# A change to a kernel

A Trainium2 kernel in Tile. Each change is traced through the code before it is run; then its result is given, and at the end why.

## The inputs

From the reference program:

~~~python
D_MODEL = 1024
BATCH = 1
SEQ = 1024
DEPTH = 1
DEC_BATCH = 1
DEC_SEQ = 32
PAST_LEN = 1024
CHUNK = 64
D_ATT = D_MODEL // 2
D_SSM = D_MODEL // 2
D_MIX = D_ATT + D_SSM
N_HEADS = D_ATT // 64
HEAD_DIM = 64
SSM_GROUP = 16
N_SSM_GROUPS = D_SSM // SSM_GROUP
STATE_DIM = 64
Q_BLOCK = 128
EPS = 1e-6
D_IN = 4 * D_ATT + 2 * D_SSM
kernel_name = 'hymba_s5_stickbreaking_stream_step'
~~~

The reference program's inputs, by name, type and shape:

~~~text
x_prompt: float32 [1, 1024, 1024]
x_sample: float32 [1, 32, 1024]
cache_k: float32 [1, 1, 1024, 8, 64]
cache_v: float32 [1, 1, 1024, 8, 64]
state_ssm_re: float32 [1, 1, 32, 64]
state_ssm_im: float32 [1, 1, 32, 64]
ln_g: float32 [1, 1024]
w_in: float32 [1, 1024, 3072]
ssm_a_re: float32 [1, 32, 64]
ssm_a_im: float32 [1, 32, 64]
ssm_log_dt: float32 [1, 32]
ssm_b_re: float32 [1, 32, 64, 16]
ssm_b_im: float32 [1, 32, 64, 16]
ssm_c_re: float32 [1, 32, 16, 64]
ssm_c_im: float32 [1, 32, 16, 64]
ssm_d: float32 [1, 512]
w_glu: float32 [1, 512, 512]
b_glu: float32 [1, 512]
g_att: float32 [1, 512]
g_ssm: float32 [1, 512]
w_out: float32 [1, 1024, 1024]
final_g: float32 [1024]
~~~

## The kernel

This version passes the check below. Parts that the changes do not touch are left out, as marked.

~~~python
import math
from contextlib import ExitStack
import concourse.bass as bass
import concourse.tile as tile
from concourse import mybir
from concourse._compat import with_exitstack
F32 = mybir.dt.float32
F32R = mybir.dt.float32r
BF = mybir.dt.bfloat16
I32 = mybir.dt.int32
AF = mybir.ActivationFunctionType
OP = mybir.AluOpType
D = 1024
TP = 1024
TS = 32
T = TP + TS
H = 8
KT = D // 128
EPS = 1e-6
TC = [(0, 256), (256, 384), (640, 416)]
NM = 416
NCH = 133
# ... lines 23 to 28 stand in the diff
PREP = [('w', 1, slice(0, 1, None)), ('x', 1), ('w', 0, slice(1, 3, None)), ('w', 1, slice(1, 3, None)), ('x', 2), ('n', 0), ('p', 3), ('x', 3), ('n', 1), ('w', 0, slice(3, 5, None)), ('p', 3), ('x', 4), ('n', 2), ('w', 1, slice(3, 5, None)), ('p', 4), ('x', 5), ('n', 3), ('w', 0, slice(5, 8, None)), ('p', 5), ('x', 6), ('n', 4), ('w', 1, slice(5, 8, None)), ('x', 7), ('n', 5), ('l', 4), ('l', 5), ('p', 60), ('n', 6), ('n', 7)]
BACK = 1000.0
PST = 34
TMB = 2
WDVE = 8
OY = 2000.0
OZ = 3000.0
PUT = 1
SL = 0.0
MAGIC = 12582912.0
TURN = 6.2831845
NEG = -1e30
CW = 1057
RATIO = (2.15, 1.2, 1.35, 0.9, 1.8, 0.7, 1.55, 0.95)
LAG = 2
GRP = 1
NWT = 4
HB = 0.0
MORE = {274: 2000, 268: -500, 119: -1000, 144: -500, 150: 1000, 206: -1500, 322: 500, 329: -1000, 17: 2000, 15: -500, 151: 1500, 131: 500, 125: -1500, 209: 1000, 118: -1000, 114: 1000, 112: 500, 190: -1500, 194: 500}
GPW = (128, 256, 384, 512, 640, 896, 1024)
ST = 2
DY = 1800.0
WY = 500.0
WSTEP = {(1, 1): 0, (2, 1): 256, (2, 5): 512}
DEC = [(2, 1, 3), (3, 0, 1)]
EARLY = (0,)
LATE = ()
ORDER = [f"{n}{m}" for n in "us" for m in range(4)] + [f"g{p}" for p in EARLY] + ["q0", "k0", "v0"] + [f"g{p}" for p in LATE]
for _p in range(1, 5):
    ORDER += ["v1"] if _p == 1 else []
    ORDER += [] if _p - 1 in EARLY + LATE else [f"g{_p - 1}"]
    ORDER += [f"v{_p}"] if 1 < _p < 4 else []
    ORDER += [f"q{_p}", f"k{_p}"] if _p < 4 else []
class Clock:
    NAMES = {"tensor": "PE", "vector": "DVE", "scalar": "ACT", "gpsimd": "POOL", "sync": "SP"}
    def __init__(self, nc):
        self.nc, self.t, self.w, self.a = nc, dict.fromkeys(self.NAMES.values(), 0.0), {}, {}
        self.free, self.bufs, self.size = {}, {}, {}
        self.dma, self.lock = 0.0, (0.0, 0.0)
        self.psum = set()
        for n, e in self.NAMES.items():
            setattr(self, n, Timed(self, getattr(nc, n), e))
    def cost(self, e, f, n, out, ins, args):
        if e == "PE":
            if f == "transpose":
                return 109.0
            if ins[1].dtype == F32:
                return max(1.77 * n, 100.0)
            return 0.4414 * n + 6
        if e == "ACT":
            return 180 + 0.83 * n
        if f == "memset":
            return 80 + 0.9 * n
        if e == "POOL":
            return 2000.0 if OP.pow in args else 180 + 1.8 * n
        if f == "tensor_tensor_scan":
            return 80 + 2.09 * n
        if f in ("tensor_scalar", "tensor_copy"):
            return 90 + 0.55 * n
        return (150 if f == "scalar_tensor_tensor" else 80) + 1.04 * n
    @staticmethod
    def span(a):
        row, at = divmod(a.offset, a.ap[0][0]) if a.ap[0][0] else (0, a.offset)
        lo = hi = at
        for st, c in a.ap[1:]:
            lo, hi = lo + min(0, st * (c - 1)), hi + max(0, st * (c - 1))
        return a.tensor.name, lo, hi + 1, row, row + a.ap[0][1]
    @staticmethod
    def last(d, n, lo, hi, r0, r1):
        return max((x[4] for x in d.get(n, ()) if x[0] < hi and lo < x[1] and x[2] < r1 and r0 < x[3]), default=0.0)
    @staticmethod
    def note(d, n, lo, hi, r0, r1, t):
        d[n] = [x for x in d.get(n, ()) if not (lo <= x[0] and x[1] <= hi and r0 <= x[2] and x[3] <= r1
                                                and x[4] <= t)] + [(lo, hi, r0, r1, t)]
    def run(self, e, f, args, kw):
        aps = [a for a in list(args) + list(kw.values()) if hasattr(a, "tensor")]
        out, ins = aps[0], aps[1:]
        size = lambda a: math.prod(c for _, c in a.ap[1:])
        o, i = self.span(out), [self.span(a) for a in ins]
        start = max([self.t[e]] + [self.last(self.w, *a) for a in i])
# ... lines 109 to 148 left out
class TimedPools:
# ... lines 150 to 153 left out
    def tile_pool(self, name, bufs=1, **kw):
# ... lines 155 to 157 left out
        self.clock, self.pool, self.name, self.bufs = clock, pool, name, bufs
# ... lines 159 to 163 left out
    def tile(self, shape, dtype, name, tag=None, bufs=None, **kw):
        t = self.pool.tile(shape, dtype, name=name, **({} if tag is None else {"tag": tag}),
                           **({} if bufs is None else {"bufs": bufs}), **kw)
        self.clock.buffer((self.name, tag or name), bufs or self.bufs, t.tensor.name if hasattr(t, "tensor") else t.name)
        return t
# ... lines 169 to 180 left out
def hymba_step(ctx, tc, xT, xn, w_in, ln_g, kcT, vc, w_glu, b_glu, w_out, g_att, g_ssm, final_g,
# ... lines 182 to 185 left out
    const = ctx.enter_context(tc.tile_pool(name="const", bufs=1))
    big = ctx.enter_context(tc.tile_pool(name="big", bufs=1))
    wst = ctx.enter_context(tc.tile_pool(name="wst", bufs=2))
    dram = ctx.enter_context(tc.tile_pool(name="dram", bufs=1, space=bass.MemoryType.DRAM))
    psum = ctx.enter_context(tc.tile_pool(name="psum", bufs=1, space=bass.MemoryType.PSUM))
    ctx.enter_context(tc.manual_schedule())
    def pt(tag, n):
        return psum.tile([128, 512], F32, name=tag, tag=tag, bufs=n)
    def p_pj():
        return pt("pj", 2)
    def p_z():
        return pt("z", 2)
    def p_tr():
        return pt("tr", 2)
    def p_pv():
        return pt("pv", 2)
    def act(out, in_, f=AF.Copy, **kw):
        nc.scalar.activation(out, in_, f, **kw)
    def tt(out, a, b, op, eng=None):
        (eng or nc.vector).tensor_tensor(out, a, b, op)
    def ts(out, a, s1, s2, o1, o2=None, eng=None):
        if o2 is None:
            (eng or nc.vector).tensor_scalar(out, a, s1, None, o1)
        else:
            (eng or nc.vector).tensor_scalar(out, a, s1, s2, o1, o2)
    lng = const.tile([128, KT], F32, name="lng")
    xh = big.tile([128, KT, T], F32R, name="xh")
    xl = big.tile([128, KT, T], F32R, name="xl")
    raw_t, hi_t, lo_t = {}, {}, {}
    NWC = 24
    def w_load(ci):
        r = wst.tile([128, KT // 2, 128], F32, name="w_raw")
        nc.scalar.dma_start(r, w_in[ci // 2][:, KT // 2 * (ci % 2):KT // 2 * (ci % 2 + 1)])
        raw_t[ci] = r
    def w_split(ci, eng=None):
        if ci % 2 == 0:
            hi_t[ci // 2] = wst.tile([128, KT, 128], F32R, name="w_hi")
            lo_t[ci // 2] = wst.tile([128, KT, 128], F32R, name="w_lo")
        c = slice(KT // 2 * (ci % 2), KT // 2 * (ci % 2 + 1))
        h, l = hi_t[ci // 2][:, c], lo_t[ci // 2][:, c]
        act(h, raw_t[ci])
        tt(l, raw_t.pop(ci), h, OP.subtract, eng or nc.gpsimd)
    U0, GS0 = 0, 4
    V, QK, GA = [[ORDER.index(f"{a}{p}") for p in range(4)] for a in ("v", "q", "g")]
    ident = const.tile([128, 128], F32, name="ident")
    identb = const.tile([128, 128], BF, name="identb")
    maskb = const.tile([128, 160], BF, name="maskb")
    ones = const.tile([128, 1], F32, name="ones")
    nc.vector.memset(ones, 1.0)
    mhalf = const.tile([128, 1], F32, name="mhalf")
    nc.vector.memset(mhalf, -0.5)
    gatt = const.tile([128, 4], F32, name="gatt")
    gssm = const.tile([128, 4], F32, name="gssm")
    bglu = const.tile([128, 4], F32, name="bglu")
    rsA = const.tile([128, 9], F32, name="rsA")
    rsS = const.tile([128, 9], F32, name="rsS")
    Q = {}
    def open_pair0():
        p0 = ctx.enter_context(tc.tile_pool(name="p0", bufs=1))
        Q["A"] = p0.tile([128, TP], F32R, name="qA")
        Q["K"] = p0.tile([128, TP], F32R, name="kA")
        qB[0] = p0.tile([128, TP], F32R, name="qB0")
        kB[0] = p0.tile([128, TP], F32R, name="kB0")
        Q["KL"] = p0.tile([128, TP], F32R, name="kLA")
        kL[0] = p0.tile([128, TP], F32R, name="kL0")
        nc.gpsimd.memset(Q["KL"][64:128].bitcast(F32), 0.0)
        nc.gpsimd.memset(kL[0][0:64].bitcast(F32), 0.0)
        vS[0] = p0.tile([128, 8, 128], F32, name="vS0")
        Q["BD"] = p0.tile([128, 4, 64], F32, name="BD")
        nc.gpsimd.memset(Q["BD"], 0.0)
        Q["KS"] = p0.tile([128, 4, TS], F32, name="KS")
        Q["p"] = p0
    qB, kB, kL, vS = {}, {}, {}, {}
    kvst = ctx.enter_context(tc.tile_pool(name="kvst", bufs=2))
    ssm_d = dram.tile([128, 4, T], F32, name="ssm_d")
    att_d = dram.tile([128, 4, T], F32, name="att_d")
    gs_d = dram.tile([128, 4, T], F32, name="gs_d")
    tga_d = dram.tile([128, 4, T], F32, name="tga_d")
    yp_d = dram.tile([T, D], F32, name="yp_d")
    vs_d = dram.tile([TS, 4, 128], F32, name="vs_d")
    def rsqrt(out, src, inv_n, t1, t2):
        g = nc.gpsimd
        ts(t1, src, inv_n, EPS, OP.mult, OP.add, g)
        tt(out, t1, mhalf[:t1.shape[0]].to_broadcast(list(t1.shape)), OP.pow, g)
        tt(t2, out, out, OP.mult, g)
# ... lines 271 to 287 stand in the diff
    sa = s2a.enter_context(tc.tile_pool(name="sa", bufs=1))
    pin = sa.tile([128, 3, 16], F32, name="pin")
    mds = [dram.tile([256, 128], F32, name=f"md{i}") for i in range(2)]
    zz = sa.tile([128, 128], F32, name="zz", tag="WT")
    nc.vector.memset(zz, 0.0)
    xTr = xT.rearrange("(k p) t -> p k t", p=128)
    rsx = const.tile([128, T], F32, name="rsx")
    xin = tc.tile_pool(name="xin", bufs=1, side="right")
    xp = xin.__enter__()
    def x_split(k, c=slice(0, T)):
        act(xh[:, k, c], xr[k][:, c], scale=lng[:, k:k + 1])
        nc.vector.scalar_tensor_tensor(xl[:, k, c], xr[k][:, c], lng[:, k:k + 1], xh[:, k, c], OP.mult, OP.subtract)
    def x_load(b):
        m, c = blk(b)
        xq[b] = xp.tile([128, D], F32, name="xq", tag=f"xr{b % KT}")
        nc.sync.dma_start(xq[b][:m], xn[c])
    def x_sq(b):
        m, _ = blk(b)
        nc.scalar.activation(xq[b][:m], xq[b][:m], AF.Square, accum_out=rst[:m, 1, b:b + 1])
    xq = {}
    rsc = const.tile([128, 9], F32, name="rsc")
    rst = const.tile([128, 2, 9], F32, name="rst")
    def x_rs():
        for b in range(9):
            if b == 1:
                x_load(8)
            yield at(xq[b], lead=300.0)
            x_sq(b)
        rsqrt(rsc, rst[:, 1], 1.0 / D, rst[:, 0], rst[:, 1])
        yield at(rsc)
        for i, (t0, n) in enumerate(TC):
            pb = p_tr()
            for b in range(t0 // 128, (t0 + n + 127) // 128):
                m, c = blk(b)
                nc.tensor.matmul(pb[:, c.start - t0:c.stop - t0], rsc[:m, b:b + 1].to_broadcast([m, 128]),
                                 ident[:m, :m], start=True, stop=True)
            act(rsx[:, t0:t0 + n], pb[:, :n])
            done.add(f"rs{i}")
            yield 3 if i == 0 else 1
    def blk(b):
        return min(128, T - 128 * b), slice(128 * b, min(T, 128 * b + 128))
    w01 = [ss.tile([128, KT, 128], F32, name="w01", tag="U", bufs=2) for _ in range(2)]
    def w01_load(c, k, eng=None):
        (eng or nc.sync).dma_start(w01[c][:, k], w_in[c][:, k])
    def w01_split(c, k):
        act(hi_t[c][:, k], w01[c][:, k])
        tt(lo_t[c][:, k], w01[c][:, k], hi_t[c][:, k], OP.subtract)
    P = sa.tile([128, 24, 16], F32, name="P")
    PW = sa.tile([128, 2, 16, 9], F32, name="PW")
    n_p = [0]
    def pv():
        n_p[0] += 1
        return P[:, n_p[0] - 1]
    def stt(out, a, sc, b_, o1, o2):
        nc.vector.scalar_tensor_tensor(out, a, sc, b_, o1, o2)
    def exp_(out, x, t1, t2):
        ts(t1, x, 1.4426950408889634, MAGIC, OP.mult, OP.add)
        yield
        ts(t1, t1, MAGIC, -126.0, OP.subtract, OP.max)
        yield
        ts(t1, t1, 127.0, None, OP.min)
        yield
        stt(t2, t1, -0.693359375, x, OP.mult, OP.add)
        yield
        stt(t2, t1, 2.12194440e-4, t2, OP.mult, OP.add)
        yield
        ts(out, t2, 1.0 / 5040, None, OP.mult)
        yield
        for i in range(6, 0, -1):
            stt(out, out, 1.0 / math.factorial(i), t2, OP.add, OP.mult)
            yield
        ts(t1, t1, 127.0, 8388608.0, OP.add, OP.mult)
        yield
        ki = sa.tile([128, 16], I32, name="ki")
        nc.vector.tensor_copy(ki, t1)
        yield
        stt(out, out, 1.0, ki.bitcast(F32), OP.add, OP.mult)
        yield
    m8, ph, pl, p8 = pv(), pv(), pv(), pv()
    are, aim, ldt = pin[:, 0], pin[:, 1], pin[:, 2]
    dt, mag, ang, fr, fi, w1, w2, w3, phi, den, x1, x2, sn, cs_, ar1 = [pv() for _ in range(15)]
# ... lines 369 to 405 left out
    def some(n):
        for _ in range(n):
            next(pa, None)
    xr = [xp.tile([128, T], F32, name=f"xr{k}") for k in range(KT)]
# ... lines 410 to 413 left out
    act(rsx[:, 0:1], ones)
    warm = p_tr()
    for _ in range(WARM):
        nc.tensor.matmul(warm[:, :128], zz, zz, start=True, stop=True)
    nc.sync.dma_start(lng, ln_g)
    first = slice(0, TC[0][1]), slice(TC[0][1], T)
    nc.sync.dma_start(xr[0][:, first[0]], xTr[:, 0, first[0]])
    w01_load(0, slice(0, 1))
# ... lines 422 to 435 left out
    nc.sync.dma_start(gssm, g_ssm)
# ... lines 437 to 443 left out
    nc.vector.memset(rst[:, 1], 1.0)
    w01_split(0, slice(0, 1))
# ... lines 446 to 460 left out
    tasks, done = [], set()
    now = [0]
    def spawn(g):
        tasks.append([0, g])
    def tick():
        now[0] += 1
        for t in list(tasks):
            while True:
                w = t[0]
                if (w not in done) if isinstance(w, str) else (w() > nc.now()) if callable(w) else (w > now[0]):
# ... lines 471 to 477 left out
    def at(*aps, lead=0.0):
        return lambda: nc.ready(*aps) - lead
# ... lines 480 to 495 left out
    def proj(ci, evac, bank=p_pj, step=None):
        wh, wl = hi_t.pop(ci), lo_t.pop(ci)
        for i, (t0, n) in enumerate(TC):
# ... lines 499 to 513 left out
    def proj_first(evacs, banks):
        ps = [[b() for _ in TC] for b in banks]
        wait = 0
        for c, k in [(0, k) for k in range(LEAD)] + [(c, k - LEAD * c) for k in range(LEAD, KT) for c in range(2)] + \
# ... lines 518 to 522 left out
            for n_, (i, f) in enumerate(mms):
                t0, n = TC[i]
# ... lines 525 to 530 left out
                if c and k == KT - 2 and f < 2:
                    w_split(4 + f, nc.vector)
                    done.add(f'w{f}')
                    if f:
                        w_load(6)
            if k == KT - 1:
                for i, (t0, n) in enumerate(TC):
# ... lines 538 to 540 left out
    def put(dst, src):
        later.append([PUT, lambda: nc.sync.dma_start(dst, src)])
    def scaled(i, t0, n, ps, st):
        o = st.tile([128, NM], F32, name="kv_out")
# ... lines 545 to 549 left out
    def split_q(p, st):
        def evac(i, t0, n, ps):
            m = min(n, TP - t0)
            c = slice(t0, t0 + m)
# ... lines 554 to 559 left out
            if m < n:
                for hh in range(2):
                    r = slice(64 * hh, 64 * hh + 64)
                    act(Q["BD"][r, p, 32 * hh:32 * hh + 32], qo[r, m:n])
        return evac
    def split_k(p, st):
        def evac(i, t0, n, ps):
            m = min(n, TP - t0)
            c = slice(t0, t0 + m)
            ko = scaled(i, t0, n, ps, st)
            put(kT_out[p * 128:(p + 1) * 128, t0:t0 + n], ko[:, :n])
# ... lines 571 to 580 left out
    def split_v(p, st):
        def evac(i, t0, n, ps):
            vo = scaled(i, t0, n, ps, st)
            put(vT_out[p * 128:(p + 1) * 128, t0:t0 + n], vo[:, :n])
            def fin():
                m = min(n, TP - t0)
                nb = m // 128
                pp = p_tr()
                for b in range(nb):
                    nc.tensor.transpose(pp[:, b * 128:(b + 1) * 128], vo[:, b * 128:(b + 1) * 128], ident)
                if m < n:
                    nc.tensor.transpose(pp[0:TS, nb * 128:(nb + 1) * 128], vo[:, m:n], ident)
                b0 = t0 // 128
                act(vS[p % 2][:, b0:b0 + nb], pp[:, :nb * 128].rearrange("p (b c) -> p b c", b=nb))
                if m < n:
                    e = pp[0:TS, nb * 128:(nb + 1) * 128]
                    vn = st.tile([128, NM], F32, name="kv_out")
                    act(vn[0:TS, 0:128], e)
                    put(vs_d[:, p], vn[0:TS, 0:128])
            later.append([5, fin])
        return evac
    def silu(i, t0, n, ps, st, dst):
        zo = scaled(i, t0, n, ps, st)
        sg = st.tile([128, NM], F32, name="kv_out")
        act(sg[:, :n], zo[:, :n], AF.Sigmoid)
        tt(sg[:, :n], sg[:, :n], zo[:, :n], OP.mult)
        put(dst[:, t0:t0 + n], sg[:, :n])
# ... lines 608 to 611 left out
    def drain(g):
        for _ in g:
            pass
    with ExitStack() as s1:
        Y1 = {}
        def open_y1():
# ... lines 618 to 620 left out
            y1 = s1.enter_context(tc.tile_pool(name="y1", bufs=1, side="right"))
            Y1["y"] = y1.tile([128, 4, T], F32, name="y_nat")
            Y1["p"] = y1
            done.add("open")
        gp = nc.gpsimd
# ... lines 626 to 639 left out
        def cm(*a):
            for _ in cms(*a):
# ... lines 642 to 676 left out
        def params_d():
# ... lines 678 to 691 left out
            for _ in cms(bb[:, 0], bb[:, 1], bm[:, 0], bm[:, 1], frb, fib, tb):
                yield dve()
            done.add("pd")
        M = {m: {} for m in range(4)}
        RT = sa.tile([128, 2, 16, NK], F32, name="RT")
        def angles():
# ... lines 698 to 718 left out
            done.add("pb")
            yield 2
            params_c()
            done.add("pc")
# ... lines 723 to 728 left out
        def s_tables(m):
            z = M[m]
            g = slice(4 * m, 4 * m + 4)
            yield from after("T", m - 1)
# ... lines 733 to 752 left out
            for _ in cmw(W.rearrange("p r q j c -> p (r q) j c"), two(Pm, 0, slice(0, 8)),
                         two(Pm, 2, slice(0, 8)), three(Bm), t):
                pass
            z.update(cb=cb, W=W, Pm=Pm, cv=cv)
            yield at(cb, cv)
            ts(cb[:, 1], cb[:, 1], -1.0, None, OP.mult, None, gp)
            ts(cv[:, 1], cv[:, 1], -1.0, None, OP.mult, None, gp)
            gp.tensor_copy(cv[:, 2], cv[:, 0])
            done.add(f"W{m}")
        def s_tables2(m):
            z = M[m]
            g = slice(4 * m, 4 * m + 4)
# ... lines 765 to 777 left out
            gp.memset(dec[:, :, 0:1], 0.0)
            gp.memset(dec[:, :, 129:130], 0.0)
# ... lines 780 to 788 left out
            done.add(f"rot{m}")
# ... lines 790 to 793 left out
            for _ in cmw(V.rearrange("p r q j c -> p (r q) j c"), two(Pm, 0, slice(1, 9)),
                         two(Pm, 3, slice(1, 9)), three(cv), t):
                pass
            done.add(f"V{m}")
        def s_mats(m):
# ... lines 799 to 801 left out
            yield at(W, cb)
            yield from after("B", m - 1)
            WT = sa.tile([128, 2, 4, 128], F32, name="WT")
            for r in range(2):
                pp = p_tr()
                for a in range(4):
                    nc.tensor.transpose(pp[:, a * 128:(a + 1) * 128],
                                        W[:, r, a].rearrange("p j c -> p (j c)"), ident)
                act(WT[:, r], pp.rearrange("p (a b) -> p a b", a=4))
# ... lines 811 to 822 left out
            rr = slice(96, 128)
# ... lines 824 to 827 left out
            yield at(Ms, lead=300.0)
            nc.sync.dma_start(md[0:128], Ms.rearrange("p c g -> p (c g)"))
            z["WT"] = WT
            done.add(f"T{m}")
            yield from after("Y", m - TMB)
            yield "open"
            Tm = Y1["p"].tile([128, 8, 128], F32, name="Tm", bufs=TMB)
            yield at(md[0:128], lead=500.0)
# ... lines 836 to 838 left out
            done.add(f"M{m}")
        def u_store(m, uj):
            yield at(uj, lead=300.0)
            UD[m] = dram.tile([8, 128, NCH], F32, name="ud", bufs=4)
            nc.sync.dma_start(UD[m].rearrange("j p n -> p j n"), uj)
            done.add(f"u{m}")
        def u_raw(m):
            uj = ss.tile([128, 8, NCH], F32, name="uj", bufs=2)
            def scale(i, t0, n):
                yield f"rs{i}"
# ... lines 849 to 852 left out
            def evac(i, t0, n, ps):
# ... lines 854 to 857 left out
                spawn(scale(i, t0, n))
            return evac
        def parts(t0, n):
            mm = min(n, TP - t0)
            return [(slice(c, c + (e - a) // 8), slice(a, e), slice(t0 + a, t0 + e))
# ... lines 863 to 865 left out
        def u_evac(m):
            uj = None
            def evac(i, t0, n, ps):
# ... lines 869 to 874 left out
                if i == 2:
                    spawn(u_store(m, uj))
            return evac
        UD = {}
        def u_load(m):
            yield f"u{m}"
            yield from after("Y", m - 2)
            yield at(UD[m], lead=500.0)
# ... lines 883 to 885 left out
            done.add(f"U{m}")
        def s_states(m):
            z = M[m]
            yield f"U{m}"
            yield f"T{m}"
            yield from after("Y", m - 2)
            U, WT = z["U"], z["WT"]
            yield at(U, WT)
            yield "open"
            b = Y1["p"].tile([128, 2, 4, NB], F32, name="bst", bufs=2)
# ... lines 896 to 904 left out
            done.add(f"B{m}")
# ... lines 906 to 908 left out
            n1 = slice(1, NB)
            gp.memset(E[:, :, :, 0:1], 0.0)
# ... lines 911 to 913 left out
            for _ in cmr(E[..., n1], rot[..., n1], b[..., n1], t[..., n1], True):
# ... lines 915 to 922 left out
            for _ in cmr(b, rot, E, t):
                yield dve()
            z["S"] = b
            done.add(f"S{m}")
            yield at(b, lead=500.0)
# ... lines 928 to 930 left out
        def s_out(m):
            z = M[m]
            yield f"S{m}"
            yield f"V{m}"
            yield f"M{m}"
            U, Tm, V, S = z["U"], z["Tm"], z["V"], z["S"]
            yield at(U, Tm, S, V, lead=SL)
            Tg = Tm.rearrange("p i (c g) -> p (i c) g", g=8)
            Y = ss.tile([128, 8, NCH], F32, name="Y")
            Yv = Y.rearrange("p (a h) n -> p h a n", h=2)
            for a0 in (0, 2):
                py = [p_z(), p_z()]
                for a in (a0, a0 + 1):
                    o = [py[g2][:, (a - a0) * NCH:(a - a0 + 1) * NCH] for g2 in range(2)]
                    for g2 in range(2):
                        nc.tensor.matmul(o[g2], Tg[:, :, 2 * a + g2], U[:, 2 * a + g2], start=True, stop=False)
                    for g2 in range(2):
                        r = slice(64 * g2, 64 * g2 + 64)
                        for ri in range(2):
                            nc.tensor.matmul(o[g2], V[r, ri, a].rearrange("p i c -> p (i c)"),
                                             S[r, ri, a, 0:NCH], start=False, stop=(ri == 1))
                for g2 in range(2):
                    act(Yv[:, g2, a0:a0 + 2], py[g2][:, :2 * NCH].rearrange("p (g n) -> p g n", g=2),
                        AF.Gelu_apprx_tanh)
                yield 1
            yd = dram.tile([128, 8, NCH], F32, name="yd", bufs=2)
            yield at(Y, lead=300.0)
            nc.sync.dma_start(yd, Y)
            yield at(yd, lead=500.0)
            yj = ss.tile([128, 8, NCH], F32, name="yj", tag="uj", bufs=2)
            nc.sync.dma_start(yj, yd.rearrange("(i c) g n -> (c g) i n", c=16))
            done.add(f"Y{m}")
            yield at(yj, lead=200.0)
            act(Y1["y"][:, m, 0:TP].rearrange("p (n i) -> p i n", i=8), yj[:, ::-1, 0:128])
            act(Y1["y"][:, m, TP:T].rearrange("p (n i) -> p i n", i=8), yj[:, ::-1, 129:133])
            done.add(f"y{m}")
        def gs_evac(m):
            def evac(i, t0, n, ps):
                put(gs_d[:, m, t0:t0 + n], scaled(i, t0, n, ps, kvst)[:, :n])
            return evac
        ev = {}
        def at_step(slot, k, f, *a):
            ev.setdefault((slot, k), []).append((f, a))
        def slot(i, g):
            for k, _ in enumerate(g):
                tick()
                for f, a in ev.pop((i + k // 24, k % 24), []):
                    f(*a)
            assert not [e for e in ev if e[0] == i], ev
        at_step(RSS // 24, RSS % 24, spawn, x_rs())
        at_step(PST // 24, PST % 24, spawn, angles())
        at_step(PST // 24, PST % 24, spawn, params_d())
        done.add("pa")
        at_step(2, 14, open_y1)
        at_step(0, 23, spawn, s_tables(0))
        for m in range(4):
            at_step(1, 0, spawn, u_load(m))
            at_step(1, 0, spawn, s_mats(m))
            if m < 3:
                at_step(1, 0, spawn, s_tables(m + 1))
            at_step(1, 0, spawn, s_out(m))
            at_step(1, 1, spawn, s_states(m))
            at_step(1, 1, spawn, s_tables2(m))
        def glu_weights():
            for f in ("V3", "T3", "B3"):
                yield f
            s2a.close()
            gw = s1.enter_context(tc.tile_pool(name="gw", bufs=1, side="right"))
            G["h"] = gw.tile([128, 4, 512], F32R, name="wgh")
            G["l"] = gw.tile([128, 4, 512], F32R, name="wgl")
            for k in range(4):
                r = gw.tile([128, 512], F32, name="wgr", bufs=2)
                nc.sync.dma_start(r, w_glu[:, k])
                yield at(r, lead=200.0)
                yield dve()
                act(G["h"][:, k], r)
                tt(G["l"][:, k], r, G["h"][:, k], OP.subtract)
            done.add("GW")
        def open_glu():
            yield "y3"
            yield "GW"
            nc.sync.dma_start(st_out, fin)
            s2.close()
# ... lines 1014 to 1020 stand in the diff
            def g(i, *a):
                yield f"rs{i}"
                yield f"u{m - 2}"
                f(i, *a)
            return lambda *a: spawn(g(*a))
        G = {}
        YH = {}
        def glu_y(i):
            t0, n = TC[i]
            gl = G["p"]
            yh = gl.tile([128, 4, NM], F32R, name="yh")
            yl = gl.tile([128, 4, NM], F32R, name="yl")
            act(yh[:, :, :n], Y1["y"][:, :, t0:t0 + n])
            tt(yl[:, :, :n], Y1["y"][:, :, t0:t0 + n], yh[:, :, :n], OP.subtract)
            YH[i] = yh, yl
        def glu(i):
            yield "G" if i == 0 else f"glu{i - 1}"
# ... lines 1038 to 1043 stand in the diff
                for k in range(4):
                    for f, (a, b) in enumerate(((G["h"], yh), (G["h"], yl), (G["l"], yh))):
                        nc.tensor.matmul(ps[:, :n], a[:, k, m * 128:(m + 1) * 128], b[:, k, :n],
                                         start=(k == 0 and f == 0), stop=(k == 3 and f == 2))
                sg = G["p"].tile([128, NM], F32, name="sg", bufs=2)
# ... lines 1049 to 1055 stand in the diff
                    act(sg[:, :n], yv, AF.Square)
# ... lines 1057 to 1088 stand in the diff
                nc.t["PE"] += 400.0
                tick()
        b0 = iter((p_z, p_z, p_pv, p_pj, p_pj, p_pv))
        slot(0, proj_first([u_raw(0), u_raw(1)], [lambda: next(b0)()] * 2))
        b2 = iter((p_z, p_z, p_pv))
        slot(2, proj(U0 + 2, lag(2), lambda: next(b2)()))
        slot(3, proj(U0 + 3, lag(3), p_c))
        for m in range(4):
            slot(4 + m, proj(GS0 + m, gs_evac(m), p_c))
        for n, p in enumerate(EARLY):
            slot(8 + n, proj(GA[p], ga_evac(p, kvst), p_c))
        until("G")
        n = 8 + len(EARLY)
        slot(n, proj(QK[0], split_q(0, kvst)))
        slot(n + 1, proj(QK[0] + 1, split_k(0, kvst)))
        slot(n + 2, proj(V[0], split_v(0, kvst)))
        for i, p in enumerate(LATE):
            slot(n + 3 + i, proj(GA[p], ga_evac(p, kvst)))
        while tasks:
            nc.t["PE"] += 400.0
            tick()
        flush()
    p1 = ctx.enter_context(tc.tile_pool(name="p1", bufs=1))
    Q["sqA"] = p1.tile([128, T], F32, name="sqA")
    s3 = ctx.enter_context(ExitStack())
    at = s3.enter_context(tc.tile_pool(name="at", bufs=1))
    qB[1] = at.tile([128, TP], F32R, name="qB1")
    kB[1] = at.tile([128, TP], F32R, name="kB1")
    kL[1] = at.tile([128, TP], F32R, name="kL1")
    nc.gpsimd.memset(kL[1][0:64].bitcast(F32), 0.0)
    vS[1] = at.tile([128, 8, 128], F32, name="vS1")
    NC_ = 2
    cbuf = [at.tile([128, CW], F32, name=f"cb{i}") for i in range(NC_)]
    own = at.tile([128, TP], BF, name="own")
    nc.gpsimd.memset(own[:, 0:TP - 128], 0.0)
    nc.vector.tensor_copy(own[:, TP - 128:TP], ident)
    n_c = [0]
    attT = {}
    flags = set()
    ratio = [1.0]
    attS = at.tile([128, 4, TS], F32, name="attS")
    SC = 1.0 / 8.0
    def z_tile(mms, width, dst):
        ps = p_z()
        for i, (a, b, nn) in enumerate(mms):
            nc.tensor.matmul(ps[:, :nn], a, b, start=(i == 0), stop=(i == len(mms) - 1))
        act(dst[0], ps[:, :width], AF.Sigmoid, scale=-SC)
        act(dst[1], ps[:, :width], AF.Sigmoid, scale=SC)
    def beta(n):
        if n <= 512:
            return at.tile([128, 512], F32, name="betaS", bufs=2)
        return at.tile([128, CW - 1], F32, name="betaL", bufs=4)
    def c_tile():
        n_c[0] += 1
        return cbuf[n_c[0] % NC_]
    def s1_unit(p, h, j, out):
        q = Q["A"] if h == 0 else qB[p % 2]
        k = Q["K"] if h == 0 else kB[p % 2]
        kl = Q["KL"] if h == 0 else kL[p % 2]
        nm = 256 * (j + 1)
        fin = None
        for t in (2 * j, 2 * j + 1):
            n = 128 * (t + 1)
            c, be = c_tile(), beta(n if t % 2 else n + 128)
            out.append(be)
            o = CW - 1 - n
            qs = slice(128 * t, 128 * t + 128)
            for s0 in range(0, nm, 512):
                e = min(s0 + 512, max(n, s0 + 256))
                w = min(e, n) - s0
                mms = [(q[:, qs], k[:, s0:e], e - s0), (q[:, qs], kl[:, s0:e], e - s0)]
                z_tile(mms, w, (c[:, o + s0:o + s0 + w], be[:, s0:s0 + w]))
                if fin is not None:
                    s1_fin(*fin)
                    fin = None
                yield 2 * (e - s0 + 6) / 2.4 + 55
            fin = c, be, n
        s1_fin(*fin)
    def s1_fin(c, be, n):
        o = CW - 1 - n
# ... lines 1169 to 1185 left out
    def pop_pv():
        _, c, f = pvq.pop(0)
# ... lines 1188 to 1196 left out
    def w_tile():
        n_w[0] += 1
        while any(i <= n_w[0] - NWT for i, _, _ in pvq):
            pop_pv()
        return at.tile([128, 512], F32, name="wt", bufs=NWT)
    def wt_copy(pp, c0, n, nk=128):
# ... lines 1203 to 1205 left out
        act(w[:nk, c0:n], pp[:nk, c0:n])
        return w
    def s3_unit(p, h, j, ba, bb_):
# ... lines 1209 to 1211 left out
        if h == 1:
# ... lines 1213 to 1215 left out
            tg = at.tile([128, 256], F32, name="tg", bufs=2)
            nc.sync.dma_start(tg, tga_d[:, p, 256 * j:256 * j + 256])
        def pv_mm(blocks, w):
            def f():
                if st["n"] == 0:
                    st["ps"] = p_pv()
                for kb, c0 in blocks:
                    r = slice(64 * (kb % 2), 64 * (kb % 2) + 64)
# ... lines 1224 to 1229 left out
        def end():
            if h == 0:
                attT[p, j] = at.tile([128, 256], F32, name="attT", bufs=4)
            a = attT[p, j]
            main = slice(64 * h, 64 * h + 64)
            oth = slice(64 - 64 * h, 128 - 64 * h)
# ... lines 1236 to 1238 left out
            if h == 1:
                c = slice(256 * j, 256 * j + 256)
                add_sq(p, c, a)
                nc.vector.scalar_tensor_tensor(a, a, gatt[:, p:p + 1], tg, OP.mult, OP.mult)
# ... lines 1243 to 1246 left out
        for kp in range(j + 1):
# ... lines 1248 to 1256 left out
            pp = p_tr()
            for b, kb, c0 in lay:
                nc.tensor.transpose(pp[:, c0:c0 + 128], b[:, 128 * kb:128 * kb + 128], ident)
            w = wt_copy(pp, 128 if last else 0, 512)
            yield 121 * len(lay)
            yield push_pv([n_w[0]], 4 * 262 / 2.4, pv_mm(blocks, w))
    def chain(*gs):
        for g in gs:
# ... lines 1265 to 1267 left out
    def k_load(qd, i):
        p = 2 * qd + i % 2
        kraw[i] = at.tile([128, 512], F32, name="kc_raw", bufs=4)
        nc.sync.dma_start(kraw[i], kcT[p * 128:(p + 1) * 128, 512 * (i // 2):512 * (i // 2) + 512])
    def v_load(qd, i):
        kraw[i] = at.tile([128, 2, 256], F32, name="kc_raw", bufs=4)
        if i == 4:
            nc.sync.dma_start(kraw[i][0:TS, 0], vs_d[:, 2 * qd:2 * qd + 2].rearrange("k p c -> k (p c)"))
# ... lines 1276 to 1278 left out
    def decode_s1(qd, out):
        c, be = c_tile(), beta(CW - 1)
        out.append(be)
        for g in range(2):
# ... lines 1283 to 1287 left out
            sg = slice(512 * g, 512 * g + 512)
            act(c[:, sg], ps, AF.Sigmoid, scale=-SC)
            act(be[:, sg], ps, AF.Sigmoid, scale=SC)
# ... lines 1291 to 1293 left out
        for i in range(2):
            r = slice(64 * i, 64 * i + 64)
            nc.tensor.matmul(ps[r, :TS], Q["BD"][:, 2 * qd + i], Q["KS"][:, 2 * qd + i], start=True, stop=False)
            nc.tensor.matmul(ps[r, :TS], identb[:, r], maskb[:, 128:160], start=False, stop=True)
        act(c[:, 1024:1056], ps[:, :TS], AF.Sigmoid, scale=-SC)
        act(be[:, 1024:1056], ps[:, :TS], AF.Sigmoid, scale=SC)
        yield 600.0
        s1_fin(c, be, CW - 1)
    def decode_s3(qd, be):
        st = {"n": 0}
        def mm(blocks, w, v, nk, last=False):
            def f():
# ... lines 1306 to 1312 left out
                if last:
                    R = at.tile([128, 64], F32, name="dec_o")
                    for i in range(4):
                        r = slice(32 * i, 32 * i + 32)
# ... lines 1317 to 1319 left out
        def end():
            pp = p_tr()
            nc.tensor.transpose(pp[0:64, 0:128], st["R"][:, 0:64], ident)
            pr = pp[0:64, 0:128].rearrange("p (a h q) -> p h a q", h=2, q=32)
            for h in range(2):
                act(attS[64 * h:64 * h + 64, 2 * qd:2 * qd + 2], pr[:, h])
            for p in (2 * qd, 2 * qd + 1):
                a = attS[:, p]
                add_sq(p, slice(TP, T), a)
                nc.vector.scalar_tensor_tensor(a, a, gatt[:, p:p + 1], tgs[:, p % 2], OP.mult, OP.mult)
                nc.sync.dma_start(att_d[:, p, TP:T], a)
            flags.add(f"dec{qd}")
        tgs = at.tile([128, 2, TS], F32, name="tgs")
        for g in range(3):
            if g == 2:
# ... lines 1335 to 1337 left out
                nc.sync.dma_start(tgs, tga_d[:, 2 * qd:2 * qd + 2, TP:T])
            nb = 4 if g < 2 else 1
            nk = 128 if g < 2 else TS
            pp = p_tr()
            for b in range(nb):
                k0 = 512 * g + 128 * b
                nc.tensor.transpose(pp[0:nk, b * 128:b * 128 + 128], be[:, k0:k0 + nk], ident)
            w = wt_copy(pp, 0, 128 * nb, nk=nk)
            idw = n_w[0]
            yield 121.0 * nb
            if g == 2:
                yield push_pv([idw], 500.0, mm([0], w, kraw.pop(4), TS, True))
# ... lines 1350 to 1362 left out
        live = []
# ... lines 1364 to 1413 left out
    def add_sq(p, c, a):
# ... lines 1415 to 1417 left out
        else:
            t = at.tile([128, 256], F32, name="sqt", bufs=2)
# ... lines 1420 to 1468 left out
    def wout_split(k):
        full = wr.pop(k, None)
        for c in range(2):
            cs = slice(512 * c, 512 * c + 512)
            r = full[:, cs] if full is not None else wr.pop((k, c))
            act(xh[:, k, cs], r)
            tt(xl[:, k, cs], r, xh[:, k, cs], OP.subtract, nc.gpsimd if c else None)
            yield WY
    HALF = (slice(0, 512), slice(512, 1024))
    LAST = (slice(0, 512), slice(512, 768), slice(768, 1024))
# ... lines 1479 to 1486 left out
    def o_load(d, b, B=B, i=None):
        n, tsl = blk(b)
        i = b if i is None else i
        nc.sync.dma_start(B["O"][:, i % 2, :, :n], d[:, :, tsl])
    def x_load_(d, b, B=B, i=None):
        n, tsl = blk(b)
        i = b if i is None else i
        nc.sync.dma_start(B["x"][i % 4][:n], d[tsl])
    def out_split(b, B=B, i=None):
        n, _ = blk(b)
# ... lines 1497 to 1501 left out
    def out_half(br, rs, b, bank, B=B, i=None):
        n, _ = blk(b)
        i = b if i is None else i
        S, x = B["S"][i % 2], B["x"][i % 4]
        for cs in HALF if n == 128 else LAST:
            m = cs.stop - cs.start
            ps = bank()
            for k in range(4):
                w = [a[:, 4 * br + k, cs] for a in (xh, xl)]
# ... lines 1511 to 1516 left out
                for f, (a, b_) in enumerate(mms):
                    nc.tensor.matmul(ps[:a.shape[1], :m], a, b_, start=(k == 0 and f == 0),
                                     stop=(k == 3 and f == len(mms) - 1))
                yield len(mms) * (m + 6) / 2.4
            o, r = x[:n, cs], rs[:n, b:b + 1]
# ... lines 1522 to 1526 left out
    def piece(t, c0):
        n = t.shape[2]
        cs = slice(c0, c0 + n)
        for k, e in ((0, None), (2, nc.gpsimd)):
            act(xh[:, 4 + k:6 + k, cs], t[:, k:k + 2])
            tt(xl[:, 4 + k:6 + k, cs], t[:, k:k + 2], xh[:, 4 + k:6 + k, cs], OP.subtract, e)
# ... lines 1533 to 1545 left out
    def out_early():
        if "S1_2" in flags and "O" not in B:
            open_out()
            for i in range(2):
                o_load(ssm_d, order[i], B, i)
# ... lines 1551 to 1559 left out
    def ssm_half():
        for i, b in enumerate(order):
            if i < 8:
                out_split(order[i + 1], B, i + 1)
            if i + 2 < 9:
                o_load(ssm_d, order[i + 2], B, i + 2)
                if i:
                    x_load_(xn, order[i + 2], B, i + 2)
            for k, c in enumerate(out_half(1, rsS, b, p_pj, B, i)):
# ... lines 1569 to 1585 left out
    def ssm_store(i):
        n, tsl = blk(order[i])
        nc.sync.dma_start(yp_d[tsl], B["x"][i % 4][:n])
    def gate(p, **kw):
        return [] if p in EARLY + LATE else [proj(GA[p], ga_evac(p, kvst), **kw)]
# ... lines 1591 to 1594 left out
    fills = [proj(V[1], split_v(1, kvst))] + gate(0) + qk(1) + gate(1) + \
        [need("att0"), proj(V[2], split_v(2, kvst))] + qk(2) + gate(2) + \
# ... lines 1597 to 1600 left out
    else:
        fills += qk(3) + [wout_pre()] + gate(3, **last)
# ... lines 1603 to 1607 left out
    with ExitStack() as s4:
        ou = s4.enter_context(tc.tile_pool(name="ou", bufs=1))
# ... lines 1610 to 1617 left out
        def norm_sum(i):
            b = order[i]
            n, tsl = blk(b)
            pp = p_tr()
            nc.tensor.matmul(pp[:n, 0:1], Q["sqA"][:, tsl], ones, start=True, stop=True)
            nc.vector.tensor_copy(rsc[:n, b:b + 1], pp[:n, 0:1])
            rsqrt(rsA[:n, b:b + 1], rsc[:n, b:b + 1], 1.0 / 512, rst[:n, 0, b:b + 1], rst[:n, 1, b:b + 1])
        R = {}
        def norm(i, c):
            n, _ = blk(order[i])
# ... lines 1628 to 1631 left out
            cs = pieces[c]
            q = r[:, 2 * (c > 0):2 * (c > 0) + 1]
            sq = ou.tile([128, 512], F32, name="sqy", bufs=2)
            nc.scalar.activation(sq[:n, :cs.stop - cs.start], C["x"][i % 4][:n, cs], AF.Square, accum_out=q)
# ... lines 1636 to 1648 left out
        def scale(i, cs=slice(0, D)):
            n, _ = blk(order[i])
            y = C["x"][i % 4][:n, cs]
            nc.vector.scalar_tensor_tensor(y, y, R[i][:n, 1:2], gf[:n, cs], OP.mult, OP.mult)
        def store(i, cs=slice(0, D)):
            n, tsl = blk(order[i])
            nc.sync.dma_start(y_out[tsl, cs], C["x"][i % 4][:n, cs])
# ... lines 1656 to 1674 left out
        for n, _ in enumerate(fill):
# ... lines 1676 to 1681 left out
        for i, b in enumerate(order):
# ... lines 1683 to 1686 left out
            for k, _ in enumerate(out_half(0, rsA, b, bank, C, i)):
# ... lines 1688 to 1703 left out
        for cs in HALF:
            scale(8, cs)
            store(8, cs)
def _layout(i):
# ... lines 1708 to 1711 left out
    perm = np.concatenate([m * 128 + np.arange(128).reshape(8, 16).T.reshape(-1) for m in range(4)])
    w = A["w_in"][0]
    q, k, v, ga, u, gs = [w[:, 512 * j:512 * j + 512] for j in range(6)]
    u, gs = u[:, perm], gs[:, perm]
    c = lambda a, m: a[:, 128 * m:128 * m + 128]
    order = [c({"u": u, "s": gs, "q": q, "k": k, "v": v, "g": ga}[n[0]], int(n[1])) for n in ORDER]
# ... lines 1718 to 1721 left out
    col = lambda a: a.reshape(-1, 128).T
# ... lines 1723 to 1734 left out
    dsk[112:128] = A["ssm_d"][0].reshape(32, 16).T
# ... lines 1736 to 1741 left out
    return {
        "xT": x.T, "xn": x, "w_in": w_in, "ln_g": col(A["ln_g"][0]),
        "kcT": A["cache_k"][0, 0].reshape(1024, 512).T, "vc": A["cache_v"][0, 0].reshape(1024, 512),
# ... lines 1745 to 1749 left out
_OUTS = [("y_out", (T, D)), ("kT_out", (512, T)), ("vT_out", (512, T)), ("st_out", (128, 4, 16))]
def kernel(**inputs):
# ... lines 1752 to 1765 left out
    y, kT, vT, st = (np.asarray(r[n]) for n, _ in _OUTS)
    heads = lambda a, n: a.T.reshape(1, 1, n, 8, 64)
    state = lambda a: a.reshape(2, 64, 16).transpose(2, 0, 1).reshape(1, 1, 32, 64)
    out = (y[:TP][None], y[TP:][None], heads(kT[:, :TP], TP), heads(vT[:, :TP], TP),
           state(st[:, 0]), state(st[:, 1]), heads(kT[:, TP:], TS), heads(vT[:, TP:], TS),
           state(st[:, 2]), state(st[:, 3]))
    return tuple(np.ascontiguousarray(a) for a in out)
~~~

## The check

Each version is built for the chip and then run in the instruction-level simulator with its race detector on. The run must end, and the outputs must be finite and agree with the reference within bounds. A version can fail by a data race, a semaphore race, a deadlock, NaN or inf, wrong values, a read of memory that it has not written, or a refusal by the build. The simulator fills memory that was never written with NaN and refuses most reads of bytes that still belong to an earlier tile. Tile gives a tile its slot at its first write; tiles of one tag take their slots in the order in which the code first writes them, while other ready work may be reordered; a deadlock over slots is found when the kernel is built. The race detector takes semaphore waits and drains, with what follows from them, as order. Queue order serves between TensorE's matmuls and transposes, except in the row-tile case below; on another engine it does not order a compute instruction's write after an earlier compute instruction's read, whatever the distance. It also counts as data races, when nothing orders them, two engines on one PSUM bank and 32-partition quadrant, reads included; two matmuls from different row tiles of one tiling mode into one bank and quadrant; and two Pool instructions in which different Q7 cores both read or both write the same 16 partitions, the cores being counted from each operand's start partition. A wait on an engine's compute instruction covers its earlier compute instructions. Most reads of SBUF or PSUM bytes last written under another tensor's name are refused, padding included.

## Change 1, to the kernel above

~~~diff
--- before.py
+++ after.py
@@ -23,6 +23,7 @@
 NB = 134
 NK = 25
 RSS = 28
+GPG = (1, 1, 0)
 LEAD = 1
 WARM = 9
 WL = {1: ((1, slice(0, 1)),), 2: ((0, slice(1, 3)), (1, slice(1, 3))), 4: ((0, slice(3, 8)),), 5: ((1, slice(3, 8)),)}
@@ -271,17 +272,21 @@
         tt(t2, t2, t1, OP.mult, g)
         ts(t2, t2, -0.5, 1.5, OP.mult, OP.add, g)
         tt(out, out, t2, OP.mult, g)
-    def sums(rs, sq):
+    def sums(i, rs, sq):
         pp = p_tr()
-        s_, a_, b_ = rsc, rst[:, 0], rst[:, 1]
-        nc.vector.memset(s_, 1.0)
-        for b in range(9):
-            n = min(128, T - 128 * b)
-            nc.tensor.matmul(pp[:n, b:b + 1], sq[:, 128 * b:128 * b + n], ones,
-                             start=True, stop=True)
-        nc.vector.tensor_copy(s_[:, 0:8], pp[:, 0:8])
-        nc.vector.tensor_copy(s_[0:TS, 8:9], pp[0:TS, 8:9])
-        rsqrt(rs, s_, 1.0 / 512, a_, b_)
+        t0, n = TC[i]
+        bs = range(t0 // 128, (t0 + n + 127) // 128)
+        c = slice(bs[0], bs[-1] + 1)
+        s_, a_, b_ = rsc[:, c], rst[:, 0, c], rst[:, 1, c]
+        if i == 2:
+            nc.vector.memset(s_, 1.0)
+        for b in bs:
+            m, e = blk(b)
+            nc.tensor.matmul(pp[:m, b:b + 1], sq[:, e.start - t0:e.stop - t0], ones, start=True, stop=True)
+        nc.vector.tensor_copy(rsc[:, bs[0]:min(8, bs[-1] + 1)], pp[:, bs[0]:min(8, bs[-1] + 1)])
+        if i == 2:
+            nc.vector.tensor_copy(rsc[0:TS, 8:9], pp[0:TS, 8:9])
+        rsqrt(rs[:, c], s_, 1.0 / 512, a_, b_)
     s2 = ExitStack()
     ss = s2.enter_context(tc.tile_pool(name="ss", bufs=1))
     s2a = s2.enter_context(ExitStack())
@@ -1014,7 +1019,6 @@
             open_pair0()
             gl = s1.enter_context(tc.tile_pool(name="gl", bufs=1, side="right"))
             G["p"] = gl
-            Y1["sq"] = gl.tile([128, T], F32, name="sqS")
             done.add("G")
         def lag(m):
             f = u_evac(m)
@@ -1038,6 +1042,7 @@
             glu_y(i)
             t0, n = TC[i]
             yh, yl = YH[i]
+            Y1["sq", i] = G["p"].tile([128, NM], F32, name="sqS", bufs=2)
             yield at(yh[:, :, :n], yl[:, :, :n], G["h"], G["l"])
             for m in range(4):
                 ps = p_z()
@@ -1049,7 +1054,7 @@
                 act(sg[:, :n], ps[:, :n], AF.Sigmoid, bias=bglu[:, m:m + 1])
                 yv = Y1["y"][:, m, t0:t0 + n]
                 tt(yv, yv, sg[:, :n], OP.mult)
-                sq = Y1["sq"][:, t0:t0 + n]
+                sq = Y1["sq", i][:, :n]
                 if m == 0:
                     act(sq, yv, AF.Square)
                 else:
@@ -1057,32 +1062,32 @@
                     tt(sq, sq, sg[:, :n], OP.add, nc.gpsimd)
                 yield 2
             done.add(f"glu{i}")
-        tg = {}
-        def gate_load(m):
-            tg[m] = G["p"].tile([128, T], F32, name="gs", tag=("yl", "yh")[m % 2])
-            nc.sync.dma_start(tg[m], gs_d[:, m])
-        def ssm_gate():
-            yield "glu2"
-            gate_load(0)
-            gate_load(1)
-            for m in range(4):
-                yield at(tg[m], lead=500.0)
-                yv = Y1["y"][:, m]
-                nc.vector.scalar_tensor_tensor(yv, yv, gssm[:, m:m + 1], tg[m], OP.mult, OP.mult)
-                sg = Y1["p"].tile([128, T], F32, name="sgs", tag="bst", bufs=2)
-                act(sg, tg[m], AF.Sigmoid)
-                tt(yv, yv, sg, OP.mult, gp)
-                put(ssm_d[:, m], yv)
-                if m < 2:
-                    gate_load(m + 2)
+        def gate(i):
+            yield f"glu{i}"
+            t0, n = TC[i]
+            cs = slice(t0, t0 + n)
+            g = [G["p"].tile([128, 2, NM], F32, name="gs", bufs=2) for _ in range(2)]
+            for h in range(2):
+                nc.sync.dma_start(g[h][:, :, :n], gs_d[:, 2 * h:2 * h + 2, cs])
+            for h in range(2):
+                gh = g[h][:, :, :n]
+                yield at(gh, lead=300.0)
+                sg = Y1["p"].tile([128, 2, NM], F32, name="sgs", tag="bst", bufs=2)
+                act(sg[:, :, :n], gh, AF.Sigmoid)
+                for m in (2 * h, 2 * h + 1):
+                    yv = Y1["y"][:, m, cs]
+                    nc.vector.scalar_tensor_tensor(yv, yv, gssm[:, m:m + 1], gh[:, m % 2], OP.mult, OP.mult)
+                yv = Y1["y"][:, 2 * h:2 * h + 2, cs]
+                tt(yv, yv, sg[:, :, :n], OP.mult, GPG[i] and gp)
+                put(ssm_d[:, 2 * h:2 * h + 2, cs], yv)
                 yield dve(yv)
-            yield at(Y1["sq"])
-            sums(rsS, Y1["sq"])
+            sums(i, rsS, Y1["sq", i])
         at_step(2, 20, spawn, glu_weights())
         at_step(6, 0, spawn, open_glu())
         for i in range(3):
             at_step(6, 0, spawn, glu(i))
-        at_step(6, 0, spawn, ssm_gate())
+        for i in range(3):
+            at_step(6, 0, spawn, gate(i))
         def until(f):
             while f not in done:
                 assert tasks
~~~

### Trace

1. The diff in its order.
 - `GPG = (1, 1, 0)`: a module constant, one flag per entry of `TC`.
 - `sums(i, rs, sq)`: works on one chunk. It touches one `tr` bank and columns of `rsc`, `rst` and `rs`.
 - `open_glu`: the `[128, T]` tile `sqS` is gone from pool `gl`.
 - `glu(i)`: allocates `Y1["sq", i]`, `[128, NM]`, tag `sqS`, bufs 2, and takes its slice from column 0.
 - `ssm_gate` and `gate_load` become `gate(i)`: `gs` tiles `[128, 2, NM]` under their own tag with bufs 2, `sgs` under tag `bst`, and two stores to `ssm_d` per chunk.
 - The spawns: three `gate(i)` in place of one `ssm_gate()`.

2. Indices of `sums`.
 - i=0: `TC[0]` is (0, 256), so `bs` is 0..1 and `c` is 0:2. Slices of `sq` are 0:128 and 128:256, and the copy takes columns 0:2.
 - i=1: (256, 384) gives `bs` 2..4 and `c` 2:5. `sq` is cut at 0, 128 and 256, and the copy takes 2:5.
 - i=2: (640, 416) gives (1056+127)//128 = 9, so `bs` is 5..8 and `c` is 5:9. Block 8 has m=32 and `sq` columns 384:416. The copy takes `5:min(8, 9)`, which is 5:8; then `rsc[0:TS, 8:9]` comes from the 32 partitions that were written.
 The three ranges cover columns 0..8 once. `blk`, `rsc` and `rst` are bound before the first call, though defined lower in the function.

3. Are unwritten bytes read in `sums`? Each `pp` column that is copied was written over the partitions read. Column 8 partitions 32..127 of `rsc` come from `nc.vector.memset(s_, 1.0)`, whose `s_` is 5:9. Each matmul has `start=True` at its own column. By the Trainium skill's PSUM page, `first_mm` clears bits and not data, so earlier columns keep their values; none accumulates later. Pool's `rsqrt` touches only SBUF: `s_`, `a_`, `b_`, `rs[:, c]` and `mhalf` broadcast to the chunk's shape. All start at partition 0, so each Q7 core stays on its own partitions. This closes.

4. Could `rsc` or `rst` still be needed by `x_rs`? Its readers are issued before `rs2`, the u chunks yield on `rs{i}`, and `glu(0)` follows `y3`. Any overlap still gets a tracked dependency, because the tiles are the same ones. `rsS` is read in `ssm_half`, issued after the task loop.

5. `sqS` with two slots. `glu(0)` and `glu(1)` take the two slots; `glu(2)` takes the slot of `sqS(0)`. Who reads `sqS(0)` last? The matmuls of `sums(0)`, issued at the end of `gate(0)`. `glu(2)` starts after `glu1`. Between `done.add("glu0")` and that point lie four trips of `glu(1)`, each with 12 matmuls over 384 columns: 48 × about 175 ns, over 8 µs, with at least eight ticks. `gate(0)` needs two loads, issued together, and two short DVE/ACT/Pool rounds.
 If it did run late, would waits form a cycle? The square of `glu(2)` on ACT would wait for `sums(0)`, and the Sigmoid of `gate(0)` might then sit behind it on ACT. That would need `gate(0)` unfinished after the whole of `glu(1)`, which the modelled costs make unlikely, though the clock's omitted lines prevent an exact count.

6. `gs` with two slots. `gate(0)` takes both, in the order h=0, h=1. `gate(1)` asks for them after `glu1`, and `gate(2)` after `glu2`. The readers are `act(sg..., gh, ...)` and the two `scalar_tensor_tensor` per half. The same 8 µs gap covers them. An early `gate(1)` load would wait on SP for ACT and DVE reads, and these depend on loads already queued ahead. The `bst` slots are two; each `sg` is read by one `tt` immediately after its write, and the `bst` states of m=3 were consumed by `s_out(3)` before `y3`. No slot cycle shows.

7. Values and aliasing. `glu(i)` scales `yv` in place and squares it, then `done.add(f"glu{i}")`; only afterwards does `gate(i)` multiply by `gssm`, so the sum of squares sees the ungated value as before. `cs` ranges are disjoint, so `glu_y(i+1)` reads untouched columns. `gh[:, m % 2]` pairs m=0,1 with half 0 and m=2,3 with half 1, matching `gs_d[:, 2 * h:2 * h + 2, cs]`. `yv` is rebound to `[128, 2, n]`, equal to `sg[:, :, :n]`. `GPG[2] and gp` is 0, and `(eng or nc.vector)` then gives VectorE. Its two SBUF inputs start at partition 0, so the quadrant hazard on the Trainium skill's VectorE page does not arise. `put` binds `dst` and `src` as arguments, so rebinding `yv` is harmless. The later `def gate(p, **kw)` rebinds the name after these generators exist.

8. The moved read: is `gs_d` written before `gate(0)` loads it? Formerly loads began after `glu2`; now after `glu0`, and both halves at once, so m=3 is needed. `gs_evac(3)` runs in slot 7, and its stores follow through `later` with `PUT` 1. A load issued ahead of them would read unwritten DRAM. `gate(0)` needs `G`, which needs `y3` and `GW`, then four trips of `glu(0)`, at least eight ticks.
 A slot is 24 steps of about 0.48 µs, near 11.6 µs. U of m=3 ends with slot 3. After it come `u_store`, `u_load`, the states and rotations, `s_out(3)`, two DMA trips through `yd`, and the final ACT copies: roughly two to four slots. Then the splits and `glu(0)` add about 8 µs. The code puts the EARLY gate projection in slot 8 and then calls `until("G")`, which fits `G` arriving near or after slot 8. Only chunk 0 of m=3 need be in DRAM for `gate(0)`. It is likely but not proved, since timing lines are left out.

9. Space. `gl` was yh 6656 + yl 6656 + sg 3328 + sqS 4224 = 20864 B; it is now 6656 + 6656 + 3328 + 3328 + 6656 = 26624 B, up 5760. `sgs` (3328) stays below the `bst` size 2·4·134·4 = 4288. Live beside it, from printed lines: const about 5792, big 67584, wst 20480, p0 30208, kvst 3328, y1 16896 + 8192 + 8576 = 33664, gw 20480. These sum to 181536; with `gl`, 208160 B. The SBUF page's 224 − 16 is about 208 KiB, leaving about 4,700. `s2` is closed before `gl` opens. Omitted tiles in const, kvst or y1 could eat into this, so it fits on printed lines only.

10. Stores to `ssm_d` cover all four m and all three chunks, six in total, and `flush()` comes before `s1` closes. `o_load(ssm_d, ...)` reads the same tile, so dependencies follow.

11. Weighing. Indices, values, engines and slots close. The riskiest new access is the early `gs_d` load, closed in probability by `yield f"glu{i}"` behind `G` and the placement of `until("G")` after slot 8; next is the small SBUF margin. The forecast is a pass.

Verdict before the run: it passes the check (chance of passing: 80 in 100).

### Result

The version deadlocked.

~~~text
DeadlockException: Deadlock detected!
Tile sqS_2218 (needed by I-2297, InstActivation from kernel.py::179) is waiting for a slot of tag 'sqS' (without tag= or offset=, a tile's tag is its name) of pool 'gl' (bufs=2); all of that tag's slots are held by sqS_1886, sqS_2042.
Tile z_2363 (needed by I-2364, InstMatmult from kernel.py::179) is waiting for a slot of tag 'z' (without tag= or offset=, a tile's tag is its name) of pool 'psum' (bufs=2); all of that tag's slots are held by z_2311, z_2339.
If the tiles on a line above must be live at the same time, raise bufs= for their tag or give some of them another tag.
  line 1768, in kernel: with tile.TileContext(nc) as tc:
~~~

## Trying a fix

Step 5 names this cycle and discounts it. I-2297 is the Square of `glu(2)` wanting sqS_2218; sqS_1886 belongs to `glu(0)`, sqS_2042 to `glu(1)`. I-2364, likely in a later `glu(2)` trip, lacks z_2363 behind z_2311 and z_2339. Issue order must be forced, for step 6's `gs` too.

~~~diff
--- before.py
+++ after.py
@@ -1040,4 +1040,6 @@
         def glu(i):
             yield "G" if i == 0 else f"glu{i - 1}"
+            if i == 2:
+                yield "sums0"
             glu_y(i)
             t0, n = TC[i]
@@ -1065,4 +1067,6 @@
         def gate(i):
             yield f"glu{i}"
+            if i:
+                yield f"sums{i - 1}"
             t0, n = TC[i]
             cs = slice(t0, t0 + n)
@@ -1083,4 +1087,5 @@
                 yield dve(yv)
             sums(i, rsS, Y1["sq", i])
+            done.add(f"sums{i}")
         at_step(2, 20, spawn, glu_weights())
         at_step(6, 0, spawn, open_glu())
~~~

`glu(2)` now starts only after `sums(0)` has been issued, so its `sqS` slot waits on earlier instructions alone; chaining the gates gives the `gs` loads the same order. `gate(0)` needs only `glu0`, so the flags form no cycle, and the last task loop drains them. No bytes are added. What remains is the early `gs_d` load, the SBUF margin, and left-out scheduling lines. A pass is likely. Chance of passing: 85 in 100.

The patched version passed the check.

The pass confirms that issuing `sums(0)` before `glu(2)` cures the deadlock; the patched version was not run on a chip. It does not separately prove the `sums{i - 1}` wait in `gate`, since no run tested either hunk alone and no message named `gs`. The opening of the fix credits step 5 with too much: step 5 names the `sqS` slot at the start of the cycle, but not the way by which the wait reaches `sums(0)`. The chunked gating stays. Given up is the freedom of `glu(2)` to start before `gate(0)` ends, and of neighbouring gates to interleave.

## Why change 1 failed

The slot rule under "The check" decides: a tile takes its slot at its first write, so the last reader of the tile that held the slot has to be issued before a write that would block that reader's queue. Before the change, `sqS` was one `[128, T]` tile. Its chunks wrote disjoint columns, no slot rotated, and `ssm_gate` read it only after `glu2`.

The second line of the message gives the way back. I-2364 is a matmul that waits for a `z` bank. The two banks in use have numbers above 2297, so the Sigmoids that read them likely stand behind the waiting Square on ACT. The matmuls of `sums(0)`, which would free sqS_1886, then stand behind I-2364 on the TensorE queue.

On a chip. The build stops while the instructions are being ordered, so no program exists and nothing reaches a chip.

The trace in hindsight. Step 5 went wrong. It found the exact slot and reader ("`glu(2)` takes the slot of `sqS(0)`"), then closed the case on modelled time: "over 8 µs, with at least eight ticks". The only flag that `glu(2)` waited for was `yield "G" if i == 0 else f"glu{i - 1}"`, which says nothing of `gate(0)`. The pace of `gate(0)` hangs on `yield at(gh, lead=300.0)` and `yield dve(yv)`, two rounds each, so a tick count cannot order it; that no `done` name joined the end of `gate(0)` to `glu(2)` was visible.

The arithmetic itself holds: 48 × about 175 ns is about 8.4 µs. Step 5 also called the cycle unlikely where it should have been followed, and it closed it by a wrong link, the Sigmoid of `gate(0)` on ACT. The matmuls of `sums(0)` read only `sqS` and `ones`, so they do not wait for that Sigmoid; the step missed the way through the `z` banks and the TensorE queue.

Step 6 leaned on the same gap for `gs`, where the same order was missing; the patched version supplies it, though no message shows that it was needed. Step 11 then counted slots among the things that "close", which repeats the error of step 5. The early `gs_d` load that step 11 ranked riskiest is not what the message reports, and the patched version, which passed, keeps that load behind `glu0`.

To carry over. When tiles of one tag rotate through `bufs` slots under a hand-written task schedule, look for what in the code issues the last reader of tile i before the first write of tile i + bufs, be it program order within one task or a `done` wait. Where nothing does, show that the reader can still run while that write waits; an estimate of elapsed time does not order them.
